# A change to a kernel

A Trainium2 kernel in Tile. Each change is traced through the code before it is run; then its result is given, and at the end why.

## The inputs

From the reference program:

~~~python
D_MODEL = 1024
BATCH = 1
SEQ = 1024
DEPTH = 1
N_ATT_HEADS = 4
ATT_DK = 64
ATT_DV = 2 * ATT_DK
ATT_QK_W = N_ATT_HEADS * 2 * ATT_DK
ATT_V_W = N_ATT_HEADS * ATT_DV
Q_BLOCK = 128
CHUNK = 128
SGU_GROUPS = 4
SGU_GROUP_DIM = 128
SGU_W = SGU_GROUPS * SGU_GROUP_DIM
IN_W = 2 * ATT_QK_W + ATT_V_W + 2 * SGU_W
BRANCH_W = ATT_V_W + SGU_W
N_EXPERTS = 16
CAP_FACTOR = 2
D_FF_EXPERT = 2048
EPS = 1e-6
kernel_name = "hybrid_diffattn_sgu_ec_moe_encoder"
_drawn_inputs = setup_inputs
def setup_inputs(seed: int = 0) -> dict:
    key = jax.random.key(seed)
    ks = jax.random.split(key, 24)
    f32 = jnp.float32
    L, D = DEPTH, D_MODEL
    nrm = lambda k, shape, scale: jax.random.normal(k, shape, f32) * scale
    return {
        "x": jax.random.normal(ks[0], (BATCH, SEQ, D), f32),
        "norm_mix_g": 1.0 + nrm(ks[1], (L, D), 0.02),
        "w_in": nrm(ks[2], (L, D, IN_W), D ** -0.5),
        "w_gate": nrm(ks[3], (L, D, 2 * D), D ** -0.5),
        "b_gate": nrm(ks[4], (L, 2 * D), 0.02),
        "lam_q1": nrm(ks[5], (L, ATT_DK), 0.1),
        "lam_k1": nrm(ks[6], (L, ATT_DK), 0.1),
        "lam_q2": nrm(ks[7], (L, ATT_DK), 0.1),
        "lam_k2": nrm(ks[8], (L, ATT_DK), 0.1),
        "subln_g": 1.0 + nrm(ks[9], (L, ATT_DV), 0.02),
        "sgu_ln_g": 1.0 + nrm(ks[10], (L, SGU_W), 0.02),
        "sgu_ln_b": nrm(ks[11], (L, SGU_W), 0.02),
        "sgu_w": nrm(ks[12], (L, SGU_GROUPS, CHUNK, CHUNK), CHUNK ** -0.5),
        "sgu_b": 1.0 + nrm(ks[13], (L, SGU_GROUPS, CHUNK), 0.02),
        "w_branch": nrm(ks[14], (L, BRANCH_W, D), (BRANCH_W // 2) ** -0.5),
        "w_out": nrm(ks[15], (L, D, D), D ** -0.5),
        "norm_ffn_g": 1.0 + nrm(ks[16], (L, D), 0.02),
        "w_router": nrm(ks[17], (L, D, N_EXPERTS), D ** -0.5),
        "w_e_gate": nrm(ks[18], (L, N_EXPERTS, D, D_FF_EXPERT), D ** -0.5),
        "w_e_up": nrm(ks[19], (L, N_EXPERTS, D, D_FF_EXPERT), D ** -0.5),
        "w_e_down": nrm(ks[20], (L, N_EXPERTS, D_FF_EXPERT, D), D_FF_EXPERT ** -0.5),
        "final_norm_g": 1.0 + nrm(ks[21], (D,), 0.02),
    }
def setup_inputs(seed=0):
    import zlib
    import numpy as np
    out = dict(_drawn_inputs(seed))
    spreads = {}
    factors = {'b_gate': 8.0,
     'lam_q1': 8.0,
     'lam_k2': 3.091,
     'subln_g': 5.011,
     'sgu_ln_g': 6.726,
     'sgu_ln_b': 7.367,
     'sgu_b': 7.644,
     'norm_ffn_g': 4.49,
     'final_norm_g': 2.749}
    for name, (base, spread) in spreads.items():
        noise = np.random.default_rng([zlib.crc32(name.encode()), seed]).standard_normal(out[name].shape)
        drawn = base * np.exp(spread * noise) if base else spread * noise
        out[name] = __import__('jax').numpy.asarray(drawn.astype(out[name].dtype))
    for name, factor in factors.items():
        out[name] = (out[name] * factor).astype(out[name].dtype)
    return out
~~~

## The kernel

This version passes the check below. Parts that the changes do not touch are left out, as marked.

~~~python
import math
from contextlib import ExitStack
import concourse.bass as bass
import concourse.tile as tile
from concourse import mybir
from concourse._compat import with_exitstack
F32 = mybir.dt.float32
F32R = mybir.dt.float32r
BF = mybir.dt.bfloat16
I32 = mybir.dt.int32
AF = mybir.ActivationFunctionType
OP = mybir.AluOpType
AX = mybir.AxisListType
S, D = 1024, 1024
H = 4
E, CAP = 16, 128
EPS = 1e-6
LAMBDA_INIT = 0.2
NSLOT = 32
NEXTRA = 16
POOLC = 768
GSA = (2,) * 10 + (3,) * 3 + (4,) * 3
MSA, ROOM, ROOM0, PF0, PF1, SA0 = 3, 36, 43, 9, 15, 1
WOS = (0, 0, 0, 0, 0, 1, 2, 3)
BGN, BG7, T1, T2, T3 = 4, 3, 2, 2, 4
LAG = 2
TAIL, LEAD, ROOM1 = 48, 8, 28
FILL = (5, 2, 1, 1) + (1, 0, 1, 0) * 7 + (1, 1, 1, 1, 1)
PU, PS_, PG, PV, PQK, PBS, PBA, PO = 0, 4, 8, 24, 28, 36, 40, 44
NPRE = 52
def slope(h):
    return 2.0 ** (-8.0 * (h + 1) / H)
def f32(ap):
    return ap.bitcast(F32)
@with_exitstack
def block_kernel(ctx, tc, x, wpre, wexp, cols, rows, sguw, out):
    nc = tc.nc
    ctx.enter_context(tc.manual_schedule())
    cst = ctx.enter_context(tc.tile_pool(name="cst", bufs=1))
    big = ctx.enter_context(tc.tile_pool(name="big", bufs=1))
    sml = ctx.enter_context(tc.tile_pool(name="sml", bufs=2))
    pre = ExitStack()
    prp = pre.enter_context(tc.tile_pool(name="prp", bufs=1))
    ext = ExitStack()
    extra = {"pool": ext.enter_context(tc.tile_pool(name="ext0", bufs=1))}
    psp = ctx.enter_context(tc.tile_pool(name="psp", bufs=1, space=bass.MemoryType.PSUM))
    drm = ctx.enter_context(tc.tile_pool(name="drm", bufs=1, space=bass.MemoryType.DRAM))
    def slot(shape, dt, name):
        return big.tile(shape, dt, name=name, tag="s", bufs=NSLOT)
    def slot2(shape, dt, name):
        return extra["pool"].tile(shape, dt, name=name, tag="s2", bufs=NEXTRA)
    def slot3(shape, dt, name):
        return extra["mid"].tile(shape, dt, name=name, tag="s3", bufs=8)
    def pbig(name, shape=(128, 1024)):
        return psp.tile(list(shape), F32, name=name, tag="P", bufs=3)
    def psml(name, shape=(128, 512)):
        return psp.tile(list(shape), F32, name=name, tag="t", bufs=2)
    mm = nc.tensor.matmul
    raw, hi, lo = {}, {}, {}
    state = {"load": 0, "split": 0, "live2": 0}
    where = {0: False, 1: False}
    NPIECE = NPRE + E * 48
    order, place = [], {}
    for j in range(E * 4 + 1):
        if j < E * 4:
            place["gu", j] = NPRE + len(order)
            order += [j * 12 + k for k in range(8)]
        if j > 0:
            place["down", j - 1] = NPRE + len(order)
            order += [(j - 1) * 12 + 8 + k for k in range(4)]
    def load(i):
        in2 = i >= NPRE and state["live2"] < (NEXTRA if i < NPIECE - TAIL else NEXTRA - 10)
        state["live2"] += in2
        where[i] = in2
        t = (slot2 if in2 else slot3 if PBS < i < PBA else slot)([128, 1024], F32, "raw")
        src = wpre[i] if i < NPRE else wexp[order[i - NPRE]]
        nc.sync.dma_start(t, src)
        raw[i] = t
    def split(i):
        new = slot3 if PBS < i < PBA else slot
        h = new([128, 1024], F32R, "whi")
        l = new([128, 1024], F32R, "wlo")
        r = raw.pop(i)
        nc.scalar.activation(h, r, AF.Copy)
        nc.vector.tensor_sub(l, r, f32(h))
        hi[i], lo[i] = h, l
        state["live2"] -= where.pop(i)
    def advance(i, sa, ra, end=NPIECE):
        while state["load"] <= min(i + ra, end - 1):
            load(state["load"])
            state["load"] += 1
        while state["split"] <= min(i + sa, end - 1):
            split(state["split"])
            state["split"] += 1
    def stream(i, sa, room):
        sa += max(0, min(LEAD - sa, (i - (NPIECE - 3 * TAIL)) // 16))
        if i >= NPIECE - TAIL:
            room = ROOM1
        while state["split"] <= min(i + sa, NPIECE - 1):
            if state["load"] == state["split"]:
                load(state["load"])
                state["load"] += 1
            split(state["split"])
            state["split"] += 1
        while state["load"] < NPIECE and state["load"] - state["split"] + 2 * (state["split"] - i) < room:
            load(state["load"])
            state["load"] += 1
    def take(i):
        return hi.pop(i), lo.pop(i)
    colt = cst.tile([128, 41 + 128], F32, name="colt")
    nc.gpsimd.dma_start(colt, cols)
    g_mix, b_gate, g_sub, g_ffn = colt[:, 0:8], colt[:, 8:24], colt[:, 24:25], colt[:, 25:33]
    g_fin = colt[:, 161:169]
    w_r = colt[:, 33:161].rearrange("p (k e) -> p k e", k=8)
    ramp = prp.tile([128, 128], F32, name="ramp")
    nc.gpsimd.iota(ramp, pattern=[[1, 128]], base=0, channel_multiplier=-1,
                   allow_small_or_imprecise_dtypes=True)
    ident = cst.tile([128, 128], F32, name="ident")
    nc.vector.tensor_scalar(ident, ramp, 0.0, None, op0=OP.is_equal)
    tri = cst.tile([128, 128], BF, name="tri")
    nc.vector.tensor_scalar(tri, ramp, 0.0, None, op0=OP.is_ge)
    ones_b = cst.tile([128, 128], BF, name="ones_b")
    nc.vector.memset(ones_b, 1.0)
    ones_f = cst.tile([128, 1], F32, name="ones_f")
    nc.vector.memset(ones_f, 1.0)
    slots_f = cst.tile([128, 128], F32, name="slots_f")
    nc.gpsimd.iota(slots_f, pattern=[[1, 128]], base=1, channel_multiplier=0,
                   allow_small_or_imprecise_dtypes=True)
    tabs = prp.tile([128, 1920], F32, name="tabs")
    nc.gpsimd.iota(tabs, pattern=[[1, 1920]], base=-896, channel_multiplier=-1,
                   allow_small_or_imprecise_dtypes=True)
    stat = cst.tile([128, 8, 8], F32, name="stat")
    acc_d = drm.tile([S, D], F32, name="acc_d")
    h2_d = drm.tile([S, D], F32, name="h2_d")
    gate_d = drm.tile([16, 128, 1024], F32, name="gate_d")
    stk_d = drm.tile([15, 128, 1024], F32R, name="stk_d")
    def bcast_row(t, lo_, n):
        nc.gpsimd.dma_start(t, bass.AP(tensor=rows.tensor, offset=rows.offset + lo_, ap=[[0, 128], [1, n]]))
    def rstd_of(dst, ssq, n, eng=None):
        nc.vector.tensor_scalar(dst, ssq, 1.0 / n, EPS, op0=OP.mult, op1=OP.add)
        nc.vector.reciprocal(dst, dst)
        nc.scalar.activation(dst, dst, AF.Sqrt)
    xt = []
    for t in range(8):
        v = slot([128, 1024], F32, "x")
        nc.sync.dma_start(v, x[t * 128:(t + 1) * 128, :])
        xt.append(v)
        if t == 3:
            load(0)
            load(1)
            state["load"] = 2
    hT = [(slot2([128, 1024], F32R, "hTh"), slot2([128, 1024], F32R, "hTl")) for _ in range(8)]
    def norm_x(n):
        for t in range(4 * n, 4 * n + 4):
            j = slot([128, 1024], F32, "junk")
            nc.scalar.activation(j, xt[t], AF.Square, accum_out=stat[:, 0, t:t + 1])
            rstd_of(stat[:, 1, t:t + 1], stat[:, 0, t:t + 1], D)
            nc.vector.tensor_scalar(xt[t], xt[t], stat[:, 1, t:t + 1], None, op0=OP.mult)
    def turn_x(n, k):
        p = psml("pT")
        for j in range(4):
            nc.tensor.transpose(p[:, j * 128:(j + 1) * 128], xt[4 * n + j][:, k * 128:(k + 1) * 128], ident)
        h_, l_ = hT[k][0][:, n * 512:(n + 1) * 512], hT[k][1][:, n * 512:(n + 1) * 512]
        nc.scalar.activation(h_, p, AF.Copy, scale=g_mix[:, k:k + 1])
        nc.vector.scalar_tensor_tensor(l_, p, g_mix[:, k:k + 1], f32(h_), op0=OP.mult, op1=OP.subtract)
    def gemm_k(p, w, n, k):
        ks, ns = slice(k * 128, (k + 1) * 128), slice(n * 512, (n + 1) * 512)
        (wh, wl), (rhh, rhl) = w, hT[k]
        mm(p[:, ns], wh[:, ks], rhh[:, ns], start=(k == 0), stop=False)
        mm(p[:, ns], wh[:, ks], rhl[:, ns], start=False, stop=False)
        mm(p[:, ns], wl[:, ks], rhh[:, ns], start=False, stop=(k == 7))
    def gemm_t(p, w):
        (wh, wl) = w
        for k in range(8):
            ks = slice(k * 128, (k + 1) * 128)
            rhh, rhl = hT[k]
            for a, b, first, last in ((wh, rhh, k == 0, False), (wh, rhl, False, False),
                                      (wl, rhh, False, k == 7)):
                for n in range(2):
                    mm(p[:, n * 512:(n + 1) * 512], a[:, ks], b[:, n * 512:(n + 1) * 512], start=first, stop=last)
    def gemm_n(p, lhs, ws):
        for k in range(8):
            lh, ll = lhs(k)
            wh, wl = ws[k // 2]
            wh, wl = wh[:, (k % 2) * 512:(k % 2 + 1) * 512], wl[:, (k % 2) * 512:(k % 2 + 1) * 512]
            mm(p, lh, wh, start=(k == 0), stop=False)
            mm(p, lh, wl, start=False, stop=False)
            mm(p, ll, wh, start=False, stop=(k == 7))
    norm_x(0)
    advance(PU, 0, 1)
    uT = []
    def u_out(p):
        u = slot([128, 1024], F32, "uT")
        nc.scalar.activation(u, p, AF.Gelu)
        uT.append(u)
    pu0, pu1 = pbig("pu"), pbig("pu")
    w0 = take(PU)
    for k in range(8):
# ... lines 199 to 232 left out
    def col_tok(t):
        return lambda k: (hT[k][0][:, t * 128:(t + 1) * 128], hT[k][1][:, t * 128:(t + 1) * 128])
# ... lines 235 to 241 left out
        nc.scalar.activation(v, p, AF.Gelu, accum_out=stat[:, 2, t:t + 1])
# ... lines 243 to 245 left out
        nc.scalar.activation(jk, v, AF.Square, accum_out=stat[:, 4, t:t + 1])
# ... lines 247 to 251 left out
    def norm_s(t):
        nc.vector.scalar_tensor_tensor(sn[t], sn[t], stat[:, 5, t:t + 1], lng[:, 0], op0=OP.mult, op1=OP.mult)
        nc.vector.tensor_add(sn[t], sn[t], lng[:, 1])
    lam = cst.tile([128, 4], F32, name="lam")
    lj = prp.tile([128, 64], F32, name="lj")
    for j in range(2):
        o = 512 + 128 * j
        nc.vector.scalar_tensor_tensor(lj, sgub[:, o:o + 64], 1.0, sgub[:, o + 64:o + 128], op0=OP.mult,
                                       op1=OP.mult, accum_out=lam[:, j:j + 1])
    def gate_block(b):
        advance(PG + b, GSA[b], GSA[b] + 3)
        p = pbig("pg")
        gemm_t(p, take(PG + b))
        g = slot([128, 1024], F32, "gst")
        nc.scalar.activation(g, p, AF.Sigmoid, bias=b_gate[:, b:b + 1])
        nc.gpsimd.dma_start(gate_d[b], g)
    bT = uT
    def spatial(g):
        p = pbig("pz")
        for c in range(8):
            mm(p[:, c * 128:(c + 1) * 128], sn[c][:, g * 128:(g + 1) * 128], swt[:, g, :], start=True, stop=True)
        z = slot([128, 8, 128], F32, "z")
        nc.vector.tensor_tensor(z, p.rearrange("p (c t) -> p c t", c=8),
                                sgub[:, None, g * 128:(g + 1) * 128].to_broadcast([128, 8, 128]), op=OP.add)
        nc.vector.tensor_mul(uT[g], uT[g], z.rearrange("p c t -> p (c t)"))
    for b in range(16):
# ... lines 278 to 281 left out
        if b == 2:
            nc.scalar.activation(tabs, tabs, AF.Abs)
            nc.scalar.activation(tabs, tabs, AF.Copy, scale=-1.0)
        if 2 <= b < 6:
            spatial(b - 2)
# ... lines 287 to 293 left out
    for tp in range(4):
        if tp:
            advance(PQK - 1, 1 if tp < 3 else 2, 4, PBS)
        p = pbig("pv")
        for j in range(2):
            gemm_n(p[:, j * 512:(j + 1) * 512], col_tok(2 * tp + j), ws)
        pr = p.rearrange("p (a h d) -> p a h d", a=2, h=H)
        for h, (vh, vl) in enumerate(vv):
            nc.scalar.activation(vh[:, 2 * tp:2 * tp + 2], pr[:, :, h], AF.Copy)
            nc.vector.tensor_sub(vl[:, 2 * tp:2 * tp + 2], pr[:, :, h], f32(vh[:, 2 * tp:2 * tp + 2]))
    ws = None
    bhl = []
    def split_b(g):
        bh, bl = slot([128, 1024], F32R, "bh"), slot([128, 1024], F32R, "bl")
        nc.scalar.activation(bh, bT[g], AF.Copy)
        nc.vector.tensor_sub(bl, bT[g], f32(bh))
        bT[g] = None
        bhl.append((bh, bl))
    stk = {}
    for pos, h in enumerate(reversed(range(H))):
        Q = [slot([128, 1024], F32R, f"Q{c}") for c in range(2)]
        K = [slot([128, 1024], F32R, f"K{c}") for c in range(2)]
        LQ = slot([128, 1024], F32R, "LQ")
        LK = slot([128, 1024], F32R, "LK")
        for j, (dst, lw, sc) in enumerate(((Q, LQ, 0.125 / slope(h)), (K, LK, 1.0))):
            advance(PQK + 2 * pos + j, 1, 3, PBS + 1)
            p = pbig("pqk")
            gemm_t(p, take(PQK + 2 * pos + j))
            for c in range(2):
                r, o = slice(64 * c, 64 * c + 64), slice(64 - 64 * c, 128 - 64 * c)
                nc.scalar.activation(dst[c][r], p[r], AF.Copy, scale=sc)
                nc.vector.scalar_tensor_tensor(lw[r], p[r], sc, f32(dst[c][r]), op0=OP.mult, op1=OP.subtract)
                nc.gpsimd.dma_start(dst[c][o], dst[c][r] if j == 0 else lw[r])
        st = [Q[0], Q[1], K[0], K[1], LQ]
        if h >= 1:
            for j in range(5):
                nc.gpsimd.dma_start(stk_d[(h - 1) * 5 + j], st[j])
        else:
            stk[h] = st
        for g in ((0,), (1,), (2, 3), ())[pos]:
            split_b(g)
    hT = None
    ext.close()
    att = ExitStack()
    attp = extra["mid"] = att.enter_context(tc.tile_pool(name="attp", bufs=1))
    oT = []
    steps = [(h, qt) for h in range(H) for qt in range(8)]
    PR, AA, AT, ZZ = {}, {}, {}, {}
    ssq = cst.tile([128, 32], F32, name="ssq")
    zall = cst.tile([128, 2, 32], F32, name="zall")
    def scores(i):
        h, qt = steps[i]
        Q0, Q1, K0, K1, LQ = stk[h]
        PR[i] = []
        for c, (Qc, Kc) in enumerate(((Q0, K0), (Q1, K1))):
            p = pbig("pS")
            r = slice(64 * c, 64 * c + 64)
            qs = slice(qt * 128, qt * 128 + 128)
            for n in range(2):
                ns = slice(n * 512, n * 512 + 512)
                mm(p[:, ns], Qc[:, qs], Kc[:, ns], start=True, stop=False)
                mm(p[:, ns], LQ[r, qs], Kc[r, ns], start=False, stop=True)
            PR[i].append(p)
        if qt == 7:
            stk.pop(h)
    def biasmax(i, c):
        h, qt = steps[i]
        if c == 0:
            ZZ[i] = sml.tile([128, 8], F32, name="zz", bufs=4)
        s = slot([128, 1024], F32, "sc")
        nc.vector.tensor_tensor_reduce(s, PR[i][c], tabs[:, 896 - qt * 128:1920 - qt * 128], -slope(h), 3.0e38,
                                       op0=OP.add, op1=OP.min, accum_out=ZZ[i][:, c:c + 1])
        PR[i][c] = s
    def expo(i, c):
        s = PR[i][c]
        nc.scalar.activation(s, s, AF.Exp, bias=ZZ[i][:, c:c + 1], scale=-1.0, accum_out=zall[:, c, i:i + 1])
    def factor(i):
        zz = ZZ[i]
        nc.vector.reciprocal(zz[:, 2:3], zall[:, 1, i:i + 1])
        nc.vector.scalar_tensor_tensor(zz[:, 3:4], zz[:, 2:3], zall[:, 0, i:i + 1], lam[:, 2:3], op0=OP.mult,
                                       op1=OP.mult)
    def weight(i):
        zz = ZZ.pop(i)
        p0, p1 = PR.pop(i)
        a, b = slice(0, POOLC), slice(POOLC, 1024)
        nc.gpsimd.tensor_tensor(p1[:, a], p1[:, a], zz[:, 3:4].to_broadcast([128, POOLC]), op=OP.mult)
        nc.gpsimd.tensor_tensor(p0[:, a], p0[:, a], p1[:, a], op=OP.add)
        nc.vector.scalar_tensor_tensor(p0[:, b], p1[:, b], zz[:, 3:4], p0[:, b], op0=OP.mult, op1=OP.add)
        AA[i] = p0
    def turn(i):
        a = AA[i]
        p = pbig("pA", (128, 8, 128))
        for k in range(8):
            nc.tensor.transpose(p[:, k, :], a[:, k * 128:(k + 1) * 128], ident)
        AA[i] = p
    def a_hi(i):
        qt = steps[i][1]
        if qt % 2 == 0:
            AT[0] = attp.tile([128, 8, 256], F32R, name="aTh", bufs=2)
            AT[1] = attp.tile([128, 8, 256], F32R, name="aTl", bufs=2)
        q2 = (qt % 2) * 128
        nc.scalar.activation(AT[0][:, :, q2:q2 + 128], AA[i], AF.Copy)
    def a_lo(i):
        h, qt = steps[i]
        q2 = (qt % 2) * 128
        nc.vector.tensor_sub(AT[1][:, :, q2:q2 + 128], AA.pop(i), f32(AT[0][:, :, q2:q2 + 128]))
        if qt % 2 == 1:
            for part in range(2):
                todo.append((h, qt // 2, AT[0], AT[1], part))
    todo = []
    OA = {}
    def av():
        if not todo:
            return
        h, g, th, tl, part = todo.pop(0)
        if part == 0 and g % 2 == 0:
            if g == 0:
                oT.append(slot([128, 1024], F32, "oT"))
            OA[0] = psml("pO")
        p = OA[0][:, (g % 2) * 256:(g % 2 + 1) * 256]
        vh, vl = vv[h]
        for k in range(4 * part, 4 * part + 4):
            mm(p, vh[:, k, :], th[:, k, :], start=(k == 0), stop=False)
            mm(p, vl[:, k, :], th[:, k, :], start=False, stop=False)
            mm(p, vh[:, k, :], tl[:, k, :], start=False, stop=(k == 7))
# ... lines 419 to 422 left out
    def gate_in(b):
        g = (slot3 if mids[0] else slot)([128, 1024], F32, "gin")
        nc.sync.dma_start(g, gate_d[b])
        return g
    late = []
    mids = [True]
    def flush():
        while late:
            f, *args = late.pop(0)
            f(*args)
    def finish(m, ns, p, dt):
        nc.vector.tensor_mul(m[:, ns], m[:, ns], p)
        if ns.stop == 1024:
            (nc.sync if dt < 6 else nc.gpsimd).dma_start(gate_d[8 + dt], m)
    def branch_b():
        for dt in range(8):
# ... lines 439 to 441 left out
            for n in range(2):
                ns = slice(n * 512, n * 512 + 512)
                p = psml("pys")
                for k in range(4):
                    o = (dt % 2) * 512 + k * 128
                    for c, (x_, y_) in enumerate(((0, 0), (0, 1), (1, 0))):
                        mm(p, w[x_][:, o:o + 128], bhl[k][y_][:, ns], start=(k == 0 and c == 0),
                           stop=(k == 3 and c == 2))
                    if k == 1:
                        yield
                late.append((finish, m, ns, p, dt))
                if dt % 2 and n == 0:
                    late.append((advance, PBS + dt // 2 + 1, 0, 1))
                yield
    g_sub8 = cst.tile([128, 1], F32, name="g_sub8")
    nc.vector.tensor_scalar(g_sub8, g_sub, 1.0 - LAMBDA_INIT, None, op0=OP.mult)
    zinv = cst.tile([128, 32], F32, name="zinv")
    ahl = []
    def squares(h):
        sq = slot([128, 1024], F32, "sq")
        nc.scalar.activation(sq, oT[h], AF.Square)
        return sq
    def sumsq(hs, sqs):
        p = pbig("pq", (128, 32))
        for h, sq in zip(hs, sqs):
            for j in range(8):
                mm(p[:, h * 8 + j:h * 8 + j + 1], sq[:, j * 128:(j + 1) * 128], ones_f, start=True,
                   stop=True)
        c = slice(8 * hs[0], 8 * hs[-1] + 8)
        nc.vector.reciprocal(zinv[:, c], zall[:, 0, c])
        nc.vector.tensor_tensor(ssq[:, c], p[:, c], zinv[:, c], op=OP.mult)
        nc.vector.tensor_mul(ssq[:, c], ssq[:, c], zinv[:, c])
        rstd_of(ssq[:, c], ssq[:, c], 128)
        nc.vector.tensor_mul(ssq[:, c], ssq[:, c], zinv[:, c])
    def subln(h):
        ah, al = slot([128, 1024], F32R, "ah"), slot([128, 1024], F32R, "al")
        sq = slot([128, 1024], F32, "sq")
        for n in range(2):
            ns = slice(n * 512, n * 512 + 512)
            p = pbig("pss", (128, 512)) if h < 3 else psml("pss")
            for j in range(4):
                c = h * 8 + n * 4 + j
                nc.tensor.transpose(p[:, j * 128:(j + 1) * 128], ssq[:, c:c + 1].to_broadcast([128, 128]), ident)
            nc.vector.scalar_tensor_tensor(sq[:, ns], oT[h][:, ns], g_sub8, p, op0=OP.mult, op1=OP.mult)
        nc.scalar.activation(ah, sq, AF.Copy)
        nc.vector.tensor_sub(al, sq, f32(ah))
        oT[h] = None
        ahl.append((ah, al))
    n = len(steps)
    advance(PBS, 0, 1)
    fill = branch_b()
    SQ = {}
    for i in range(-1, n + 2 + LAG):
        if i == -1:
            for _ in range(FILL[0]):
                next(fill, None)
                flush()
        if i + 1 < n:
            h, qt = steps[i + 1]
            if h < 3 and qt < 5:
                stk.setdefault(h + 1, []).append(slot([128, 1024], F32R, f"ST{qt}"))
                nc.gpsimd.dma_start(stk[h + 1][qt], stk_d[h * 5 + qt])
            scores(i + 1)
        if LAG <= i < n + LAG:
            turn(i - LAG)
            a_hi(i - LAG)
        av()
        for _ in range(FILL[i + 1] if i >= 0 else 0):
            next(fill, None)
        if i + 1 < n:
            biasmax(i + 1, 0)
# ... lines 513 to 531 left out
    for _ in range(4):
        next(fill, None)
        flush()
    sumsq((3,), (sq,))
    for _ in fill:
        flush()
    flush()
    bT = uT = bhl = None
    mids[0] = False
    att.close()
    pre.close()
    moe = ExitStack()
    extra["pool"] = moe.enter_context(tc.tile_pool(name="ext1", bufs=1))
    srp = moe.enter_context(tc.tile_pool(name="srp", bufs=1))
    mT = [(slot2([128, 8, 128], F32R, "mh"), slot2([128, 8, 128], F32R, "ml")) for _ in range(8)]
    state["live2"] = 16
    def branch_a(p, w, dt, ks):
        for k in ks:
            o = (dt % 2) * 512 + k * 128
            for c, (x_, y_) in enumerate(((0, 0), (0, 1), (1, 0))):
                for n in range(2):
                    ns = slice(n * 512, n * 512 + 512)
                    mm(p[:, ns], w[x_][:, o:o + 128], ahl[k][y_][:, ns], start=(k == 0 and c == 0),
                       stop=(k == 3 and c == 2))
    P, W, G = {}, {}, {}
    def mix(d):
        ga, gb = G[d]
        nc.vector.tensor_mul(ga, ga, P.pop(d))
        (nc.gpsimd if d < 6 else nc.vector).tensor_tensor(ga, ga, gb, op=OP.add)
    def spread(d):
        ga, gb = G.pop(d)
        for t, (mh, ml) in enumerate(mT):
            nc.scalar.activation(mh[:, d, :], ga[:, t * 128:(t + 1) * 128], AF.Copy)
            nc.vector.tensor_sub(ml[:, d, :], ga[:, t * 128:(t + 1) * 128], f32(mh[:, d, :]))
# ... lines 566 to 569 left out
        P[dt] = pbig("pya")
# ... lines 571 to 592 left out
    P = W = None
# ... lines 594 to 596 left out
    wr = cst.tile([128, 8, 16], F32, name="wr")
# ... lines 598 to 600 left out
    def prefetch(n):
        for _ in range(n):
            load(state["load"])
            state["load"] += 1
    aux = cst.tile([128, 8, 16, 5], BF, name="aux")
    tmp = srp.tile([128, 8, 16], F32, name="auxt")
# ... lines 607 to 610 left out
    affw = srp.tile([128, 8, 32], F32, name="affw")
    nc.vector.memset(affw, 0.0)
    aff = affw[:, :, 0:16]
    theta = cst.tile([16, 1], F32, name="theta")
    sgn = cst.tile([64, 1], F32, name="sgn")
    nc.vector.memset(sgn, -1.0)
    nc.vector.memset(sgn[0:32], 1.0)
    def sort_steps(t, n):
# ... lines 619 to 621 left out
        cur = srp.tile([64, 128], F32, name="row", bufs=2)
        nc.vector.tensor_scalar(cur[:rows_], pt[:rows_], sgn[:rows_] if t == 0 else -1.0, None, op0=OP.mult)
        yield
        dst = srp.tile([64, 128], F32, name="srt", bufs=3)
        for r in range(16):
            yield
            nc.vector.max(dst[:rows_, 8 * r:8 * r + 8], cur[:rows_])
            if r < 15:
                yield
                nx = srp.tile([64, 128], F32, name="srw", bufs=4)
# ... lines 632 to 635 left out
    def merge_steps(t):
        o = SRT.pop(t)
        if t % 2 and t < 6:
            v = srp.tile([16, 128], F32, name="bit", bufs=4)
# ... lines 640 to 642 left out
        m = srp.tile([16, 128], F32, name="bit", bufs=4)
        nc.vector.scalar_tensor_tensor(m, o, -1.0, TOP[0], op0=OP.mult, op1=OP.max)
        d = 64 if t < 7 else 0
        while d:
            nx = srp.tile([16, 128], F32, name="bit", bufs=4)
# ... lines 648 to 656 left out
    SRT, TOP, SG, MG = {}, [None], [], []
    merged = [0]
    def start_sort(t, n):
        g = sort_steps(t, n)
        next(g)
        SG.append(g)
    turn_of = [0]
    def bg(n):
        for _ in range(n):
# ... lines 666 to 678 left out
    def load_x(t):
        xr = slot([128, 1024], F32, "xr")
        nc.sync.dma_start(xr, x[t * 128:(t + 1) * 128, :])
        X2[t] = xr
    def out_k(p, t, k, n0, nn):
        mh, ml = mT[t]
        wh, wl = wo[k]
        for a, b, f, l in ((mh, wh, k == 0, False), (mh, wl, False, False), (ml, wh, False, k == 7)):
            for n in range(nn):
                mm(p[:, n * 512:(n + 1) * 512], a[:, k, :], b[:, (n0 + n) * 512:(n0 + n + 1) * 512],
                   start=f, stop=l)
    def route_a(t, h0=0, nh=2):
        xr = X2[t]
        cs = slice(h0 * 512, (h0 + nh) * 512)
        if h0 == 0:
            RT[t] = (slot([128, 8, 128], F32, "xT"), slot([128, 1024], F32, "h2"),
                     sml.tile([128, 8], F32, name="rs", bufs=3))
# ... lines 696 to 711 left out
    PL = {}
    def logits(t, ks):
        xT = RT[t][0]
        if ks[0] == 0:
            PL[t] = psml("pl", (128, 16))
        for k in ks:
            mm(PL[t], xT[:, k, :], wr[:, k, :], start=(k == 0), stop=(k == 7))
    def route_b(t, n=0):
        rs = RT.pop(t)[2]
        pl = PL.pop(t)
        nc.vector.tensor_reduce(rs[:, 2:3], pl, axis=AX.X, op=OP.max)
        nc.vector.scalar_tensor_tensor(rs[:, 3:4], rs[:, 2:3], -1.0, rs[:, 1:2], op0=OP.mult, op1=OP.mult)
        nc.scalar.activation(aff[:, t, :], pl, AF.Exp, bias=rs[:, 3:4], scale=rs[:, 1:2], accum_out=rs[:, 4:5])
        bg(n)
        nc.vector.reciprocal(rs[:, 5:6], rs[:, 4:5])
        nc.vector.tensor_scalar(aff[:, t, :], aff[:, t, :], rs[:, 5:6], None, op0=OP.mult)
    def store_x(t):
        nc.gpsimd.dma_start(acc_d[t * 128:t * 128 + 128, :], X2[t])
# ... lines 730 to 748 left out
    P = [pbig("po", (128, 512)) for _ in range(2)]
# ... lines 750 to 783 left out
    gt = cst.tile([128, 8, 16], BF, name="gt")
    eq = cst.tile([128, 8, 16], BF, name="eq")
    nc.vector.tensor_tensor(gt, aff, thbb, op=OP.is_gt)
    nc.vector.tensor_tensor(eq, aff, thbb, op=OP.is_equal)
    def prefix(p, m, last, first=True):
        mm(p, tri, m, start=first, stop=False)
        for t in range(1, 8):
            mm(p[:, t:, :], ones_b, m[:, t - 1:t, :].to_broadcast([128, 8 - t, 16]), start=False,
               stop=last and t == 7)
# ... lines 793 to 802 left out
    slotm = cst.tile([128, 8, 16], F32, name="slotm")
    sel = srp.tile([128, 8, 16], F32, name="sel")
# ... lines 805 to 808 left out
    IDX, GV, XS, XT, HT, GU = {}, {}, {}, {}, {}, {}
    OH = {}
    def prep(e):
        oh = OH[e] = slot([128, 8, 128], BF, "oh")
        nc.vector.tensor_tensor(oh, slots_f[:, None, :].to_broadcast([128, 8, 128]),
                                slotm[:, :, e:e + 1].to_broadcast([128, 8, 128]), op=OP.is_equal)
    def gather(e):
        oh = OH.pop(e)
        pa = psml("pa", (128, 8))
        for t in range(8):
            mm(pa[:, 0:5], oh[:, t, :], aux[:, t, e, :], start=(t == 0), stop=(t == 7))
        ax = sml.tile([128, 8], F32, name="ax", bufs=3)
        nc.vector.tensor_copy(ax[:, 0:5], pa[:, 0:5])
        idx = sml.tile([128, 1], I32, name="idx", bufs=3)
        nc.vector.scalar_tensor_tensor(idx, ax[:, 0:1], 128.0, ax[:, 1:2], op0=OP.mult, op1=OP.add)
        nc.vector.tensor_add(ax[:, 5:6], ax[:, 2:3], ax[:, 3:4])
        nc.vector.tensor_add(ax[:, 6:7], ax[:, 5:6], ax[:, 4:5])
        xs = slot([128, 1024], F32, "xs")
        nc.gpsimd.indirect_dma_start(out=xs, out_offset=None, in_=h2_d[:, :],
                                     in_offset=bass.IndirectOffsetOnAxis(ap=idx[:, :1], axis=0))
        IDX[e], GV[e], XS[e] = idx, ax[:, 6:7], xs
    def xst(e, parts=(0, 1)):
        if parts[0] == 0:
            XT[e] = slot([128, 8, 128], F32R, "xh"), slot([128, 8, 128], F32R, "xl")
        xh, xl = XT[e]
        for j in parts:
            pt = psml("pxs", (128, 4, 128))
            for k in range(4):
                nc.tensor.transpose(pt[:, k, :], XS[e][:, (4 * j + k) * 128:(4 * j + k + 1) * 128], ident)
            js = slice(4 * j, 4 * j + 4)
            nc.scalar.activation(xh[:, js], pt, AF.Copy)
            nc.vector.tensor_sub(xl[:, js], pt, f32(xh[:, js]))
        if parts[-1] == 1:
            XS.pop(e)
    def gu(e, q, hooks):
        xh, xl = XT[e]
        p = pbig("pgu")
        base = place["gu", e * 4 + q]
        for k in range(8):
            if k in hooks:
                hooks[k]()
            stream(base + k, MSA, ROOM)
            wh, wl = take(base + k)
            for a, b, f, l in ((xh, wh, k == 0, False), (xh, wl, False, False), (xl, wh, False, k == 7)):
                for n in range(2):
                    mm(p[:, n * 512:(n + 1) * 512], a[:, k, :], b[:, n * 512:(n + 1) * 512], start=f, stop=l)
        hh = slot([128, 2, 512], F32, "hh")
        nc.scalar.activation(hh[:, 0], p[:, 0:512], AF.Silu)
        nc.vector.tensor_mul(hh[:, 1], hh[:, 0], p[:, 512:1024])
        HT[e, q] = hh
    Y = {}
    def turn_h(e, q):
        hh = HT[e, q]
        pt = psml("pht", (128, 4, 128))
        for f in range(4):
            nc.tensor.transpose(pt[:, f, :], hh[:, 1, f * 128:(f + 1) * 128], ident)
        ht = slot([128, 2, 4, 128], F32R, "ht")
        nc.scalar.activation(ht[:, 0], pt, AF.Copy)
        nc.vector.tensor_sub(ht[:, 1], pt, f32(ht[:, 0]))
        HT[e, q] = ht
    def down(e, q):
        ht = HT.pop((e, q))
        if q == 0:
            Y[e] = pbig("py") if e < E - 1 else [pbig("py", (128, 512)) for _ in range(2)]
        base = place["down", e * 4 + q]
        parts = ((0, 0), (0, 1), (1, 0))
        if (e, q) != (E - 1, 3):
            for f in range(4):
                stream(base + f, MSA, ROOM)
                w = take(base + f)
                for c, (a, b) in enumerate(parts):
                    for n in range(2):
                        p = Y[e][:, n * 512:(n + 1) * 512] if e < E - 1 else Y[e][n]
                        mm(p, ht[:, a, f, :], w[b][:, n * 512:(n + 1) * 512],
                           start=q == 0 and f == 0 and c == 0, stop=q == 3 and f == 3 and c == 2)
                if e == E - 1:
                    next(FIN, None)
        else:
            stream(base, 8, ROOM)
            ws = [take(base + f) for f in range(4)]
            for n in range(2):
                for f in range(4):
                    for c, (a, b) in enumerate(parts):
                        mm(Y[e][n], ht[:, a, f, :], ws[f][b][:, n * 512:(n + 1) * 512], start=False,
                           stop=f == 3 and c == 2)
        if q == 3 and e < E - 1:
            y = slot([128, 1024], F32, "y")
            nc.scalar.activation(y, Y.pop(e), AF.Copy, scale=GV[e])
            nc.gpsimd.indirect_dma_start(out=acc_d[:, :], out_offset=bass.IndirectOffsetOnAxis(
                ap=IDX[e][:, :1], axis=0), in_=y, in_offset=None, compute_op=OP.add)
    LAST = {}
    rsf = cst.tile([128, 2, 8], F32, name="rsf")
    def finals():
        gn = LAST["gn"] = slot2([128, 1024], F32, "gn")
        p = pbig("pgn")
        for k in range(8):
            nc.tensor.transpose(p[:, k * 128:(k + 1) * 128], g_fin[:, k:k + 1].to_broadcast([128, 128]), ident)
        nc.scalar.activation(gn, p, AF.Copy)
        own = LAST["own"] = slot2([128, 1024], F32, "own")
        nc.gpsimd.indirect_dma_start(out=own, out_offset=None, in_=acc_d[:, :],
                                     in_offset=bass.IndirectOffsetOnAxis(ap=IDX[E - 1][:, :1], axis=0))
        fx = LAST["fx"] = []
        j = slot([128, 1024], F32, "fj")
        yield
        for t in range(11):
            if t < 8:
                v = slot2([128, 1024], F32, "fx")
                nc.sync.dma_start(v, acc_d[t * 128:(t + 1) * 128, :])
                fx.append(v)
            if t > 2:
                nc.scalar.activation(j, fx[t - 3], AF.Square, accum_out=rsf[:, 0, t - 3:t - 2])
            yield
    def final_out(t):
        fx = LAST["fx"][t]
        nc.vector.scalar_tensor_tensor(fx, fx, rsf[:, 1, t:t + 1], LAST["gn"], op0=OP.mult, op1=OP.mult)
        nc.sync.dma_start(out[t * 128:(t + 1) * 128, :], fx)
    def own_rows():
        e = E - 1
        y, j = slot([128, 1024], F32, "y"), slot([128, 1024], F32, "fj")
        rs = sml.tile([128, 8], F32, name="rs", bufs=3)
        for n in range(2):
            ns = slice(n * 512, n * 512 + 512)
            nc.vector.scalar_tensor_tensor(y[:, ns], Y[e][n], GV[e], LAST["own"][:, ns], op0=OP.mult, op1=OP.add)
            nc.scalar.activation(j[:, ns], y[:, ns], AF.Square, accum_out=rs[:, 5 * n:5 * n + 1])
        final_out(7)
        nc.vector.tensor_add(rs[:, 0:1], rs[:, 0:1], rs[:, 5:6])
        rstd_of(rs[:, 1:2], rs[:, 0:1], D)
        nc.vector.scalar_tensor_tensor(j, y, rs[:, 1:2], LAST["gn"], op0=OP.mult, op1=OP.mult)
        nc.gpsimd.indirect_dma_start(out=out[:, :], out_offset=bass.IndirectOffsetOnAxis(
            ap=IDX[e][:, :1], axis=0), in_=j, in_offset=None)
    FIN = finals()
    prep(0)
    gather(0)
    stream(NPRE, SA0, ROOM0)
    xst(0)
    prev = None
    for e in range(E):
        for q in range(4):
            hooks = {}
            if prev:
                hooks[4] = lambda p=prev: turn_h(*p)
            if e + 1 < E:
                hooks.update({0: {1: lambda: prep(e + 1), 6: lambda: gather(e + 1)},
                              2: {6: lambda: xst(e + 1, (0,))},
                              3: {2: lambda: xst(e + 1, (1,))}}.get(q, {}))
            elif q == 1:
                hooks[6] = lambda: next(FIN)
            elif q >= 2:
                own_hooks = {k: (lambda: next(FIN, None)) for k in range(8)}
                own_hooks[4] = lambda p=prev: (turn_h(*p), next(FIN, None))
                hooks = own_hooks
            gu(e, q, hooks)
            if (e, q) == (E - 1, 3):
                rstd_of(rsf[:, 1], rsf[:, 0], D)
                for t in range(3):
                    final_out(t)
            if prev:
                down(*prev)
            prev = (e, q)
    turn_h(*prev)
    for t in range(3, 7):
        final_out(t)
    down(*prev)
    own_rows()
    moe.close()
def _pack(inputs):
    import numpy as np
    a = {k: np.asarray(v) for k, v in inputs.items()}
    w_in, w_gate, w_br, w_out = a["w_in"][0], a["w_gate"][0], a["w_branch"][0], a["w_out"][0]
    def cols(w):
        return [b.reshape(8, 128, 128).transpose(1, 0, 2).reshape(128, 1024)
                for b in np.split(w, w.shape[1] // 128, axis=1)]
    def wide(w):
        return [w[256 * j:256 * j + 256].reshape(2, 128, 512).transpose(1, 0, 2).reshape(128, 1024)
                for j in range(4)]
    def branch(w):
        v = w.reshape(4, 128, 4, 2, 128).transpose(2, 1, 3, 0, 4)
        return [v[j].reshape(128, 1024) for j in range(4)]
# ... lines 987 to 1006 left out
def kernel(**inputs):
    import numpy as _np
    import concourse.bacc as _bacc
    from concourse.bass_utils import run_bass_kernel_spmd as _run
    nc = _bacc.Bacc("TRN2", target_bir_lowering=False, num_devices=1)
    arrays, args = {}, []
    for name, a in _pack(inputs):
        a = _np.ascontiguousarray(a)
        arrays[name] = a
        args.append(nc.dram_tensor(name, a.shape, mybir.dt.from_np(a.dtype), kind="ExternalInput").ap())
    args.append(nc.dram_tensor("out_0", (S, D), F32, kind="ExternalOutput").ap())
# ... lines 1018 to 1022 left out
~~~

## The check

Each version is built for the chip and then run in the instruction-level simulator with its race detector on. The run must end, and the outputs must be finite and agree with the reference within bounds. A version can fail by a data race, a semaphore race, a deadlock, NaN or inf, wrong values, a read of memory that it has not written, or a refusal by the build. The simulator fills memory that was never written with NaN and refuses most reads of bytes that still belong to an earlier tile. Tile gives a tile its slot at its first write; tiles of one tag take their slots in the order in which the code first writes them, while other ready work may be reordered; a deadlock over slots is found when the kernel is built. The race detector takes semaphore waits and drains, with what follows from them, as order. Queue order serves between TensorE's matmuls and transposes, except in the row-tile case below; on another engine it does not order a compute instruction's write after an earlier compute instruction's read, whatever the distance. It also counts as data races, when nothing orders them, two engines on one PSUM bank and 32-partition quadrant, reads included; two matmuls from different row tiles of one tiling mode into one bank and quadrant; and two Pool instructions in which different Q7 cores both read or both write the same 16 partitions, the cores being counted from each operand's start partition. A wait on an engine's compute instruction covers its earlier compute instructions. Most reads of SBUF or PSUM bytes last written under another tensor's name are refused, padding included.

## Change 1, to the kernel above

~~~diff
--- before.py
+++ after.py
@@ -24,7 +24,7 @@
 WOS = (0, 0, 0, 0, 0, 1, 2, 3)
 BGN, BG7, T1, T2, T3 = 4, 3, 2, 2, 4
 LAG = 2
-TAIL, LEAD, ROOM1 = 48, 8, 28
+LEAD = 5
 FILL = (5, 2, 1, 1) + (1, 0, 1, 0) * 7 + (1, 1, 1, 1, 1)
 PU, PS_, PG, PV, PQK, PBS, PBA, PO = 0, 4, 8, 24, 28, 36, 40, 44
 NPRE = 52
@@ -69,7 +69,7 @@
             place["down", j - 1] = NPRE + len(order)
             order += [(j - 1) * 12 + 8 + k for k in range(4)]
     def load(i):
-        in2 = i >= NPRE and state["live2"] < (NEXTRA if i < NPIECE - TAIL else NEXTRA - 10)
+        in2 = i >= NPRE and state["live2"] < NEXTRA
         state["live2"] += in2
         where[i] = in2
         t = (slot2 if in2 else slot3 if PBS < i < PBA else slot)([128, 1024], F32, "raw")
@@ -93,9 +93,7 @@
             split(state["split"])
             state["split"] += 1
     def stream(i, sa, room):
-        sa += max(0, min(LEAD - sa, (i - (NPIECE - 3 * TAIL)) // 16))
-        if i >= NPIECE - TAIL:
-            room = ROOM1
+        sa += max(0, min(LEAD, (i - (NPIECE - 112)) // 16))
         while state["split"] <= min(i + sa, NPIECE - 1):
             if state["load"] == state["split"]:
                 load(state["load"])
@@ -133,7 +131,7 @@
     acc_d = drm.tile([S, D], F32, name="acc_d")
     h2_d = drm.tile([S, D], F32, name="h2_d")
     gate_d = drm.tile([16, 128, 1024], F32, name="gate_d")
-    stk_d = drm.tile([15, 128, 1024], F32R, name="stk_d")
+    stk_d = drm.tile([12, 128, 1024], F32R, name="stk_d")
     def bcast_row(t, lo_, n):
         nc.gpsimd.dma_start(t, bass.AP(tensor=rows.tensor, offset=rows.offset + lo_, ap=[[0, 128], [1, n]]))
     def rstd_of(dst, ssq, n, eng=None):
@@ -311,24 +309,18 @@
         bhl.append((bh, bl))
     stk = {}
     for pos, h in enumerate(reversed(range(H))):
-        Q = [slot([128, 1024], F32R, f"Q{c}") for c in range(2)]
-        K = [slot([128, 1024], F32R, f"K{c}") for c in range(2)]
-        LQ = slot([128, 1024], F32R, "LQ")
-        LK = slot([128, 1024], F32R, "LK")
-        for j, (dst, lw, sc) in enumerate(((Q, LQ, 0.125 / slope(h)), (K, LK, 1.0))):
+        st = [slot([128, 1024], F32R, f"st{j}") for j in range(4)]
+        for j, sc in enumerate((0.125 / slope(h), 1.0)):
             advance(PQK + 2 * pos + j, 1, 3, PBS + 1)
             p = pbig("pqk")
             gemm_t(p, take(PQK + 2 * pos + j))
-            for c in range(2):
-                r, o = slice(64 * c, 64 * c + 64), slice(64 - 64 * c, 128 - 64 * c)
-                nc.scalar.activation(dst[c][r], p[r], AF.Copy, scale=sc)
-                nc.vector.scalar_tensor_tensor(lw[r], p[r], sc, f32(dst[c][r]), op0=OP.mult, op1=OP.subtract)
-                nc.gpsimd.dma_start(dst[c][o], dst[c][r] if j == 0 else lw[r])
-        st = [Q[0], Q[1], K[0], K[1], LQ]
-        if h >= 1:
-            for j in range(5):
-                nc.gpsimd.dma_start(stk_d[(h - 1) * 5 + j], st[j])
-        else:
+            hi_, lo_ = st[2 * j], st[2 * j + 1]
+            nc.scalar.activation(hi_, p, AF.Copy, scale=sc)
+            nc.vector.scalar_tensor_tensor(lo_, p, sc, f32(hi_), op0=OP.mult, op1=OP.subtract)
+            if h >= 1:
+                for i in range(2):
+                    nc.gpsimd.dma_start(stk_d[(h - 1) * 4 + 2 * j + i], st[2 * j + i])
+        if h == 0:
             stk[h] = st
         for g in ((0,), (1,), (2, 3), ())[pos]:
             split_b(g)
@@ -343,17 +335,16 @@
     zall = cst.tile([128, 2, 32], F32, name="zall")
     def scores(i):
         h, qt = steps[i]
-        Q0, Q1, K0, K1, LQ = stk[h]
-        PR[i] = []
-        for c, (Qc, Kc) in enumerate(((Q0, K0), (Q1, K1))):
-            p = pbig("pS")
-            r = slice(64 * c, 64 * c + 64)
-            qs = slice(qt * 128, qt * 128 + 128)
-            for n in range(2):
-                ns = slice(n * 512, n * 512 + 512)
-                mm(p[:, ns], Qc[:, qs], Kc[:, ns], start=True, stop=False)
-                mm(p[:, ns], LQ[r, qs], Kc[r, ns], start=False, stop=True)
-            PR[i].append(p)
+        qh, ql, kh, kl = stk[h]
+        qs = slice(qt * 128, qt * 128 + 128)
+        ps = [pbig("pS") for _ in range(2)]
+        for n in range(2):
+            ns = slice(n * 512, n * 512 + 512)
+            for j, (q_, k_) in enumerate(((qh, kh), (qh, kl), (ql, kh))):
+                for c in range(2):
+                    r = slice(64 * c, 64 * c + 64)
+                    mm(ps[c][:, ns], q_[r, qs], k_[r, ns], start=(j == 0), stop=(j == 2))
+        PR[i] = ps
         if qt == 7:
             stk.pop(h)
     def biasmax(i, c):
@@ -498,9 +489,9 @@
                 flush()
         if i + 1 < n:
             h, qt = steps[i + 1]
-            if h < 3 and qt < 5:
+            if h < 3 and qt < 4:
                 stk.setdefault(h + 1, []).append(slot([128, 1024], F32R, f"ST{qt}"))
-                nc.gpsimd.dma_start(stk[h + 1][qt], stk_d[h * 5 + qt])
+                nc.gpsimd.dma_start(stk[h + 1][qt], stk_d[h * 4 + qt])
             scores(i + 1)
         if LAG <= i < n + LAG:
             turn(i - LAG)
@@ -884,7 +875,6 @@
                 if e == E - 1:
                     next(FIN, None)
         else:
-            stream(base, 8, ROOM)
             ws = [take(base + f) for f in range(4)]
             for n in range(2):
                 for f in range(4):
@@ -899,29 +889,47 @@
     LAST = {}
     rsf = cst.tile([128, 2, 8], F32, name="rsf")
     def finals():
+        while state["load"] < NPIECE or state["live2"] >= NEXTRA - 1:
+            yield
         gn = LAST["gn"] = slot2([128, 1024], F32, "gn")
         p = pbig("pgn")
         for k in range(8):
             nc.tensor.transpose(p[:, k * 128:(k + 1) * 128], g_fin[:, k:k + 1].to_broadcast([128, 128]), ident)
         nc.scalar.activation(gn, p, AF.Copy)
+        p = None
         own = LAST["own"] = slot2([128, 1024], F32, "own")
         nc.gpsimd.indirect_dma_start(out=own, out_offset=None, in_=acc_d[:, :],
                                      in_offset=bass.IndirectOffsetOnAxis(ap=IDX[E - 1][:, :1], axis=0))
-        fx = LAST["fx"] = []
+        state["live2"] += 2
         j = slot([128, 1024], F32, "fj")
+        fx, age = LAST["fx"], []
         yield
-        for t in range(11):
-            if t < 8:
-                v = slot2([128, 1024], F32, "fx")
-                nc.sync.dma_start(v, acc_d[t * 128:(t + 1) * 128, :])
-                fx.append(v)
-            if t > 2:
-                nc.scalar.activation(j, fx[t - 3], AF.Square, accum_out=rsf[:, 0, t - 3:t - 2])
+        done = 0
+        while done < 8:
+            if len(fx) < 8 and state["live2"] < NEXTRA:
+                t = len(fx)
+                fx.append(slot2([128, 1024], F32, "fx"))
+                nc.sync.dma_start(fx[t], acc_d[t * 128:(t + 1) * 128, :])
+                state["live2"] += 1
+                age.append(0)
+            for t in range(len(age)):
+                age[t] += 1
+            if done < len(fx) and age[done] > 3:
+                nc.scalar.activation(j, fx[done], AF.Square, accum_out=rsf[:, 0, done:done + 1])
+                done += 1
+                LAST["squared"] = done
             yield
-    def final_out(t):
-        fx = LAST["fx"][t]
-        nc.vector.scalar_tensor_tensor(fx, fx, rsf[:, 1, t:t + 1], LAST["gn"], op0=OP.mult, op1=OP.mult)
-        nc.sync.dma_start(out[t * 128:(t + 1) * 128, :], fx)
+    def roots():
+        c = slice(LAST["rooted"], LAST["squared"])
+        LAST["rooted"] = c.stop
+        rstd_of(rsf[:, 1, c], rsf[:, 0, c], D)
+    def final_out():
+        t = LAST["out"]
+        if t < LAST["rooted"]:
+            LAST["out"] = t + 1
+            fx = LAST["fx"][t]
+            nc.vector.scalar_tensor_tensor(fx, fx, rsf[:, 1, t:t + 1], LAST["gn"], op0=OP.mult, op1=OP.mult)
+            nc.sync.dma_start(out[t * 128:(t + 1) * 128, :], fx)
     def own_rows():
         e = E - 1
         y, j = slot([128, 1024], F32, "y"), slot([128, 1024], F32, "fj")
@@ -930,12 +938,12 @@
             ns = slice(n * 512, n * 512 + 512)
             nc.vector.scalar_tensor_tensor(y[:, ns], Y[e][n], GV[e], LAST["own"][:, ns], op0=OP.mult, op1=OP.add)
             nc.scalar.activation(j[:, ns], y[:, ns], AF.Square, accum_out=rs[:, 5 * n:5 * n + 1])
-        final_out(7)
         nc.vector.tensor_add(rs[:, 0:1], rs[:, 0:1], rs[:, 5:6])
         rstd_of(rs[:, 1:2], rs[:, 0:1], D)
         nc.vector.scalar_tensor_tensor(j, y, rs[:, 1:2], LAST["gn"], op0=OP.mult, op1=OP.mult)
         nc.gpsimd.indirect_dma_start(out=out[:, :], out_offset=bass.IndirectOffsetOnAxis(
             ap=IDX[e][:, :1], axis=0), in_=j, in_offset=None)
+    LAST.update(fx=[], squared=0, rooted=0, out=0)
     FIN = finals()
     prep(0)
     gather(0)
@@ -951,23 +959,29 @@
                 hooks.update({0: {1: lambda: prep(e + 1), 6: lambda: gather(e + 1)},
                               2: {6: lambda: xst(e + 1, (0,))},
                               3: {2: lambda: xst(e + 1, (1,))}}.get(q, {}))
-            elif q == 1:
-                hooks[6] = lambda: next(FIN)
-            elif q >= 2:
-                own_hooks = {k: (lambda: next(FIN, None)) for k in range(8)}
-                own_hooks[4] = lambda p=prev: (turn_h(*p), next(FIN, None))
-                hooks = own_hooks
+            elif q:
+                for k in range(8):
+                    def hook(k=k, p=prev):
+                        if k == 4:
+                            turn_h(*p)
+                        next(FIN, None)
+                        if q == 3:
+                            roots() if k == 1 else final_out() if k > 2 else None
+                    hooks[k] = hook
             gu(e, q, hooks)
             if (e, q) == (E - 1, 3):
-                rstd_of(rsf[:, 1], rsf[:, 0], D)
-                for t in range(3):
-                    final_out(t)
+                roots()
+                stream(NPIECE - 8, 8, ROOM)
             if prev:
                 down(*prev)
             prev = (e, q)
     turn_h(*prev)
-    for t in range(3, 7):
-        final_out(t)
+    while LAST["out"] < 8:
+        if LAST["out"] == LAST["rooted"]:
+            while LAST["squared"] == LAST["rooted"]:
+                next(FIN)
+            roots()
+        final_out()
     down(*prev)
     own_rows()
     moe.close()
~~~

### Trace

1. The hunks in order.
 - Constants: `TAIL`, `ROOM1` go, `LEAD = 5`.
 - `load`: the cap on tag "s2" becomes a flat `NEXTRA` = 16.
 - `stream`: the ramp starts at `NPIECE - 112`, and room no longer drops.
 - `stk_d`: 12 entries instead of 15.
 - Q/K preparation: four "s" tiles per head, with no cross-half DMA.
 - `scores`: two "P" tiles, six K=64 matmuls per 512 columns.
 - Reload: 4 pieces with index `h * 4 + qt`.
 - `down`: the last `stream` goes.
 - `finals`: starts only on a condition, then paces its loads by `live2`. It takes gn/own/fx in "s2", pgn in "P" and fj in "s".
 - `roots`/`final_out`: keep counters in `LAST`.
 - Main loop: hooks on every k for e=15, q≥1, then a drain loop.

2. `stk_d` indices. The store is `stk_d[(h - 1) * 4 + 2 * j + i]`: h=3 gives 8..11, h=1 gives 0..3. The reload for head h+1 reads `stk_d[h * 4 + qt]`: h=0 gives 0..3, h=2 gives 8..11. Every entry is written before it is read, in the order qh, ql, kh, kl, and `qh, ql, kh, kl = stk[h]` unpacks that order.

3. Are the new scores the same sum? The old form gave qh·kh + qh·kl through the stacked halves, plus ql·kh. The new list (qh,kh), (qh,kl), (ql,kh) over `r` gives those three products for each c. Operands share start partition 0 or 64. `start=(j == 0)` clears one 2 KiB bank, and each (c, n) pair owns its bank, because `ns` is 512 fp32 wide. The values agree.

4. Row tiles. c=0 uses partitions 0-63 and c=1 uses 64-127, alternating in issue. The PSUM page of the Trainium skill says different row tiles must not write one bank at once. `ps[0]` and `ps[1]` are two live "P" tiles of 4 KiB, two banks each, so each bank sees one row tile per score. No shared bank exists here.

5. Q/K writes: `hi_` is written by ScalarE over all 128 partitions, and `lo_` by VectorE with one PSUM input `p` and one SBUF input. Both are legal, and no partition is left unwritten. Per head there are 4 "s" tiles where there were 6, so pressure falls.

6. Piece numbers. NPIECE = 52 + 768 = 820. For j≥1, `place["gu", j]` = 48 + 12j. So (15,1) starts at 780, (15,2) at 792 and (15,3) at 804; down(15,2) is 812..815 and down(15,3) is 816..819. In gu(15,3), i=811 with sa = 3 + min(5, 103//16) = 8 splits up to 819. The removed `stream` in the last `down` therefore has nothing left to split, and `take(816..819)` finds its keys.

7. Tag "s", 32 slots. With `room` 36, after the start with `ROOM0` = 43 has run down and while loads are still to come, a stream call ends at 36 tiles in all, up to 16 of them in "s2", which leaves about 20 in "s". When sa steps up, two splits happen with no load, so about 22. XT (2), hh/ht (2), fj and y add to that, still below 32. In expert 14 next-expert XT, xs and oh add four more, still below.

8. Tag "s2". gn and own are taken only at `live2` ≤ 14, giving 16, and fx only at `live2 < NEXTRA`. All loads are out by then. After the last split `live2` is at most 10, so the drain loop's `next(FIN)` always advances. When `squared == rooted` with `out == rooted` below 8, `done` is below 8, so no StopIteration arises. This closes.

9. When does `finals` get past its first `while`? For i≥788, sa=8, so split = i+9, and loads stop at load - split + 18 = 36, so load = i+27. At i=792 load is 819. At i=793, which is k=1 of gu(15,2), it is 820. Before that, `state["load"] < NPIECE` keeps yielding through all of q=1 and hooks k=0,1 of q=2.

10. The second condition is `live2 >= 15`. At hook k of q=2 (k≥2) the raws number 20-k: 18 at k=2, 14 at k=6. `live2` cannot exceed the raws, so by the k=6 hook it is at most 14. The generator therefore passes the `while` at some hook from k=2 to k=6 of gu(15,2), whatever the split between "s" and "s2".

11. What holds "P" at that point? `pbig` has `tag="P", bufs=3`. In iteration (15,1), `down(15,0)` executed `Y[e] = ... [pbig("py", (128, 512)) for _ in range(2)]`. Both tiles were written at f=0, and both are last read in `own_rows`. A narrower shape still takes a whole slot of the tag: two slots. gu(15,2) has `p = pbig("pgu")`, first written at k=0 and accumulated until k=7, then read for Silu: the third slot.

12. `p = pbig("pgn")` is first written by the transposes issued inside the hook, between k-1 and k of that accumulation. It needs a fourth slot. Could one be free? Y's last accessors come after `down(15,3)`. pgu's remaining matmuls come after this hook in the same TensorE order, and its reader needs them. In the previous code the first `next(FIN)` ran at q=1, k=6, before `Y[15]` existed, so pgn had a slot. The later start loses it. `p = None` in the generator frees nothing here.

13. Could the order move matmuls past the transposes? The kernel is under `tc.manual_schedule()`, and each remaining pgu matmul stands after the pgn transposes on the same engine. Other space: "P" uses 3×2 banks and "t" 2×1, all eight, so no bank is spare either.

14. Remaining places. `own` reads `acc_d` after expert 14's scatter, since FIN begins at q≥1. All `final_out` calls precede `own_rows`, so the scatter into `out` comes last. `roots` is called at q=3, k=1 with possibly an empty slice only if nothing had been squared. The hooks from q=2 on make that unlikely, and it would be reached after the point in step 12.

15. Weighing. Attention, stacking, "s" and "s2" close. The pgn allocation during gu(15,2) is certain on every schedule: three "P" tiles are live and the fourth waits on work queued behind it. The forecast is a slot deadlock found at build time.

Verdict before the run: it deadlocks (chance of passing: 5 in 100).

### Result

The version deadlocked.

~~~text
DeadlockException: Deadlock detected!
Tile pgn_16709 (needed by I-16710, InstMatmult from kernel.py::897) is waiting for a slot of tag 'P' of pool 'psp' (bufs=3); all of that tag's slots are held by pgu_16635, py_16583, py_16584.
If the tiles on a line above must be live at the same time, raise bufs= for their tag or give some of them another tag.
  line 1032, in kernel: with tile.TileContext(nc) as tc:
~~~

## Trying a fix

Step 12 found it: pgn_16709 is the fourth tile of tag 'P' (bufs=3), behind pgu_16635, py_16583 and py_16584. A repair must give `pgn` space that frees during gu(15,2); two half-width tiles of tag "t" do, leaving the late start intact.

~~~diff
--- before.py
+++ after.py
@@ -893,8 +893,10 @@
             yield
         gn = LAST["gn"] = slot2([128, 1024], F32, "gn")
-        p = pbig("pgn")
-        for k in range(8):
-            nc.tensor.transpose(p[:, k * 128:(k + 1) * 128], g_fin[:, k:k + 1].to_broadcast([128, 128]), ident)
-        nc.scalar.activation(gn, p, AF.Copy)
+        for n in range(2):
+            p = psml("pgn")
+            for k in range(4):
+                c = 4 * n + k
+                nc.tensor.transpose(p[:, k * 128:(k + 1) * 128], g_fin[:, c:c + 1].to_broadcast([128, 128]), ident)
+            nc.scalar.activation(gn[:, n * 512:(n + 1) * 512], p, AF.Copy)
         p = None
         own = LAST["own"] = slot2([128, 1024], F32, "own")
~~~

Tag "t" has two one-bank slots, and by then its last user, `pht`, has all its readers issued ahead, so neither half waits on later work. The remaining risk is `roots` with an empty slice. Starting at k=6 of gu(15,2), the `live2` counts give four squares by k=1 of gu(15,3) and eight by k=5, so both slices are nonempty. A hidden race or a fault in `finals` remains possible, but less likely than a pass. Chance of passing: 84 in 100.

The patched version passed the check.

The run confirms that the kernel now builds and that its outputs agree; the patched version was not run on a chip. It cures the fault: `pgn` takes slots that come free through work issued ahead of it, and the late start stays. The word "must" in the forecast is too strong: `pgn` could also be written and read before the first `down` of expert 15, as in the code before the change. The price is two ScalarE copies where there was one, and two slots of tag "t". The forecast's start at k=6 and its square counts were not printed by the run; nonempty slices of `roots` agree with the pass. Those counts also rest on left-out lines, since no printed line gives back the 16 that `state["live2"] = 16` sets beside `mT`.

## Why change 1 failed

A tile waits at its first write until a slot of its tag is free, so at least one slot of the tag must come free without work that is held behind that write, by a fixed engine order as under `tc.manual_schedule()` here or by data. The first-write rule is the check's; the message shows all three slots held. Before the change, `hooks[6] = lambda: next(FIN)` at q == 1 ran ahead of the first `down` of expert 15, which kept these lines safe.

On a chip. The build stops while the instructions are being ordered, so no program exists and nothing reaches a chip.

The trace in hindsight. Steps 9 to 12 decided it, and they hold: gu(15, 2) starts at piece 792, load reaches 820 after i = 793, and the raws at hook k are 20 - k, so 14 at k = 6. Step 13 counts banks rightly, but tag "t" had slots that come free there, which is what the repair uses. Step 14 weighs the empty slice only for the `roots` call at k=1; the call after `gu` needs new squares as well. The message does not print which hook was reached. The patched version keeps the stacking, score, "s" and `live2` code of the failing one, so the pass settles those doubts for the simulator. No second fault showed.

To carry over. When a change moves a tile's first write, for instance behind a condition in a generator, find the earliest and latest place where it can land. Count there the tiles of its tag that only work held behind that write releases, by a fixed engine order as under `tc.manual_schedule()` or by data, including narrow tiles that each take a full slot and a half-accumulated tile around the place; they must leave at least one slot.
